# A change to a kernel

A Trainium2 kernel in raw Bass for eight cores. Each change is traced through the code before it is run; then its result is given, and at the end why.

## The inputs

From the reference program:

~~~python
D_MODEL = 1024
BATCH = 1
SEQ = 512
DEPTH = 1
DEC_BATCH = 1
DEC_SEQ = 32
PAST_LEN = 1024
CHUNK = 64
EPS = 1e-6
H_A = 8
Q_LORA = 384
KV_LORA = 256
NOPE = 64
ROPE = 32
V_A = 64
ROPE_THETA = 10000.0
Q_BLOCK = 128
MLA_SCALE = (NOPE + ROPE) ** -0.5
H_B = 8
DH_B = 64
BAND_PREV = 8
BAND = (BAND_PREV + 1) * CHUNK
WINDOW_B = BAND_PREV * CHUNK
REL_CLIP = 256
BAND_SCALE = DH_B ** -0.5
PEER_HEADS = 8
N_KEYS = 128
N_EXPERTS = N_KEYS * N_KEYS
D_KEY = 256
TOPK = 16
PEER_BLOCK = 128
PLE_DIM = 256
IN_SPLITS = (Q_LORA, KV_LORA, ROPE, H_B * DH_B, H_B * DH_B, H_B * DH_B, D_MODEL, D_MODEL)
IN_COLS = sum(IN_SPLITS)
kernel_name = "hybrid_mla_band_peer_stream_step"
_drawn_inputs = setup_inputs
def setup_inputs(seed: int = 0) -> dict:
    key = jax.random.key(seed)
    ks = iter(jax.random.split(key, 40))
    nrm = lambda shape, s=1.0: jax.random.normal(next(ks), shape, jnp.float32) * s
    gain = lambda shape: 1.0 + nrm(shape, 0.05)
    wb = min(WINDOW_B, PAST_LEN)
    return {
        "x_prompt": nrm((BATCH, SEQ, D_MODEL)),
        "x_sample": nrm((DEC_BATCH, DEC_SEQ, D_MODEL)),
        "cache_latent": nrm((DEPTH, DEC_BATCH, PAST_LEN, KV_LORA)),
        "cache_krope": nrm((DEPTH, DEC_BATCH, PAST_LEN, ROPE)),
        "cache_band_k": nrm((DEPTH, DEC_BATCH, wb, H_B, DH_B)),
        "cache_band_v": nrm((DEPTH, DEC_BATCH, wb, H_B, DH_B)),
        "p_prompt": nrm((DEPTH, BATCH, SEQ, PLE_DIM)),
        "p_sample": nrm((DEPTH, DEC_BATCH, DEC_SEQ, PLE_DIM)),
        "g_mix": gain((DEPTH, D_MODEL)),
        "w_in": nrm((DEPTH, D_MODEL, IN_COLS), D_MODEL ** -0.5),
        "g_q_lora": gain((DEPTH, Q_LORA)),
        "g_kv_lora": gain((DEPTH, KV_LORA)),
        "w_uq": nrm((DEPTH, Q_LORA, H_A * (NOPE + ROPE)), Q_LORA ** -0.5),
        "w_uk": nrm((DEPTH, KV_LORA, H_A, NOPE), KV_LORA ** -0.5),
        "w_uv": nrm((DEPTH, KV_LORA, H_A, V_A), KV_LORA ** -0.5),
        "rel_bias": nrm((DEPTH, H_B, 2 * REL_CLIP + 1), 0.1),
        "w_a_proj": nrm((DEPTH, H_A * V_A, D_MODEL), (H_A * V_A) ** -0.5),
        "w_b_proj": nrm((DEPTH, H_B * DH_B, D_MODEL), (H_B * DH_B) ** -0.5),
        "w_out": nrm((DEPTH, D_MODEL, D_MODEL), D_MODEL ** -0.5),
        "g_ffn": gain((DEPTH, D_MODEL)),
        "w_query": nrm((DEPTH, D_MODEL, PEER_HEADS * D_KEY), D_MODEL ** -0.5),
        "sub_keys": nrm((DEPTH, PEER_HEADS, 2, N_KEYS, D_KEY // 2), (D_KEY // 2) ** -0.5),
        "expert_u": nrm((DEPTH, N_EXPERTS, D_MODEL), D_MODEL ** -0.5),
        "expert_v": nrm((DEPTH, N_EXPERTS, D_MODEL), 0.5),
        "g_ple": gain((DEPTH, D_MODEL)),
        "w_ple_gate": nrm((DEPTH, D_MODEL, D_MODEL), D_MODEL ** -0.5),
        "w_ple_proj": nrm((DEPTH, PLE_DIM, D_MODEL), PLE_DIM ** -0.5),
        "g_final": gain((D_MODEL,)),
    }
def setup_inputs(seed=0):
    import zlib
    import numpy as np
    out = dict(_drawn_inputs(seed))
    spreads = {}
    factors = {'g_q_lora': 4.268, 'rel_bias': 3.13, 'g_ple': 6.317}
    for name, (base, spread) in spreads.items():
        noise = np.random.default_rng([zlib.crc32(name.encode()), seed]).standard_normal(out[name].shape)
        drawn = base * np.exp(spread * noise) if base else spread * noise
        out[name] = __import__('jax').numpy.asarray(drawn.astype(out[name].dtype))
    for name, factor in factors.items():
        out[name] = (out[name] * factor).astype(out[name].dtype)
    return out
~~~

## The kernel

This version passes the check below. Parts that the changes do not touch are left out, as marked.

~~~python
from contextlib import ExitStack
import numpy as np
import concourse.bass as bass
from concourse import mybir
F32 = mybir.dt.float32
F32R = mybir.dt.float32r
U32 = mybir.dt.uint32
ALU = mybir.AluOpType
ACT = mybir.ActivationFunctionType
AXX = mybir.AxisListType.X
AXXY = mybir.AxisListType.XY
CORES = 8
P = 128
D = 1024
KD = D // P
SEQ, SAMP, PAST = 512, 32, 1024
T = SEQ + SAMP
H2 = T // 2
CH = SEQ // CORES
OS = SAMP // CORES
R = CH + OS
OWN = SEQ - CH
QL, KVL, NOPE, ROPE = 384, 256, 64, 32
HEADS, PAIRS = 8, 4
NQ, NC = QL // P, KVL // P
LATW = KVL + 2 * ROPE
LATU = KVL + ROPE
LATQ = LATU // 4
MLA_SCALE = float(NOPE + ROPE) ** -0.5
BAND_SCALE = 0.125
WIN = 512
BANDK = WIN + SAMP
MLAK = PAST + SAMP
MLA3 = MLAK // 3
SR = HEADS * OS
NEG = -1e30
REMOVED = -3e38
EPS = 1e-6
TT = 5
KB = PAST // P + 1
NK = 128
TOPK = 16
BUFS = 6
SLOTS, SLOT = 5, 4096
C_IDENT, C_ONES, C_IOTA, C_PAIR, C_PAIRS, C_EPS, C_END = 0, 128, 256, 272, 400, 404, 405
G_MIX, G_Q, G_PLE, G_FFN, G_END = 0, 8, 11, 19, 27
PANELS = [("latent", 1), ("bk", 3), ("cq", 2), ("gate0", 4), ("up", 0), ("gate1", 1), ("bq", 2), ("gate2", 4), ("gate3", 1),
          ("bv", 0), ("mla_cache", 2), ("uv_bias", 4), ("band_cache", 3), ("a_proj", 1), ("b_proj", 0), ("out0", 2),
          ("out1", 4), ("query0", 1), ("query1", 3), ("query2", 0), ("query3", 2), ("ple0", 4)]
SLOT_OF = dict(PANELS)
X_SLOTS = [("up", 0), ("up", 2 * T), ("up", 4 * T), ("latent", KD * LATU)]
USED = {"latent": [("lat_out", 5), ("squared", KD)], "cq": [("cq_out", 1)], "gate0": [("gate_out", 1)], "up": [("qlat_out", 4)],
# ... lines 53 to 56 left out
UNITS = PAIRS + 1
SAMPLE_UNIT = 3
HALF = D // 2
ROUTE_PARTS = 16
EXP_PART = 10
SAMPLE_STEPS = 9
def picks_of(u):
    return SR * TOPK // P if u == SAMPLE_UNIT else TOPK
def pair_of(u):
    return u if u < SAMPLE_UNIT else u - 1
def schedule():
    items = [(u, k) for u in range(UNITS) for k in range(picks_of(u))]
    beside = [[] for _ in items]
    for at, names in [(0, "query_copy 2"), (2, "score 2"), (3, "repeat 1, repeat_copy 1"), (6, "score_copy 2, query 3"),
                      (9, "query_copy 3"), (16, "score 3"), (18, "score_copy 3"), (20, "value 0"), (22, "value_copy 0"),
                      (26, "score 4"), (28, "score_copy 4")]:
        for name in names.split(", "):
            what, u = name.split()
            beside[at].append((what, int(u)))
    for u, first, end in ((1, 0, 8), (2, 9, 19), (3, 19, 30), (4, 31, 42)):
        for j in range(ROUTE_PARTS):
            beside[first + j * (end - first) // ROUTE_PARTS].append(("part", u, j))
    first = items.index((SAMPLE_UNIT + 1, 0))
    for j, k in enumerate((1, 2, 4, 5, 7, 9, 11, 12, 13)):
        beside[first + k].append(("sample", j))
    def both(what, j):
        return [(what, j), (what + "_copy", j)]
    steps = both("query", 0) + [("rows", 0)] + both("score", 0) + [("norm", 0)] + both("repeat", 0)
    for j in range(ROUTE_PARTS):
        steps += {4: [("norm_sum", 0), ("norm_copy", 0)], 7: [("norm_inverse", 0)]}.get(j, []) + [("part", 0, j)]
    steps += both("query", 1) + both("score", 1) + [("query", 2)]
    for item, others in zip(items, beside):
        steps += [("pick",) + item] + others
    return steps
def rows_of(t):
    return P if t < TT - 1 else SAMP
def accumulate(nc, out, pairs):
    n = len(pairs)
    for j, (lhs, rhs) in enumerate(pairs):
        last = nc.tensor.matmul(out, lhs, rhs, start=j == 0, stop=j == n - 1)
    return last
def layer(nc, d):
    with ExitStack() as outer:
        named = {}
        def S(name):
            if name not in named:
                named[name] = outer.enter_context(nc.semaphore(name))
            return named[name]
        def sb(c, name, shape, dtype=F32):
            return c.enter_context(nc.sbuf_tensor(name, shape, dtype))
        ps = outer.enter_context(nc.psum_tensor("banks", [P, 8, 512], F32))
        with ExitStack() as c:
            ring = sb(c, "ring", [P, SLOTS, SLOT])
        ring_low = sb(outer, "ring_low", [P, SLOTS, SLOT], F32R)
# ... lines 111 to 114 left out
        small = sb(outer, "small", [P, 72])
        spare = sb(outer, "spare", [1, 8])
        with ExitStack() as c:
            h_low = sb(c, "h_low", [P, KD, T], F32R)
# ... lines 119 to 134 left out
            with ExitStack() as first:
                lat_high = sb(first, "lat_high", [P, KD, LATU], F32R)
                lat_low = sb(first, "lat_low", [P, KD, LATU], F32R)
            bandK = sb(c, "bandK", [P, PAIRS, T])
# ... lines 139 to 170 left out
        with ExitStack() as c:
# ... lines 172 to 186 left out
            qTS = sb(c, "qTS", [P, 2, HEADS * 36])
            score = sb(c, "score", [P, 2, NK])
            top = sb(c, "top", [P, 2, TOPK])
            at = sb(c, "at", [P, 2, TOPK], U32)
# ... lines 191 to 193 left out
            where = sb(c, "where", [P, TOPK], U32)
            part = sb(c, "part", [P, 2, TOPK], U32)
            partf = sb(c, "partf", [P, 2, TOPK])
            hit = sb(c, "hit", [P, 2, TOPK, TOPK])
# ... lines 198 to 214 left out
        def slot_in(name):
            before = [n for n, s in PANELS[1:] if s == SLOT_OF[name]]
            return S(f"slot_in{SLOT_OF[name]}"), 16 * (before.index(name) + 1)
        def panel(name, k, n, first=0):
            return ring[:, SLOT_OF[name], first:first + k * n].rearrange("p (k n) -> p k n", k=k)
        latw = panel("latent", KD, LATU)
# ... lines 221 to 229 left out
        steps = schedule()
        items = [s[1:] for s in steps if s[0] == "pick"]
        sr = slice(CH, R)
        W_CUT = KD // 2
        def low(name):
            return ring_low[:, SLOT_OF[name], 0:KD * 512].rearrange("p (k n) -> p k n", k=KD)
        def x_of(c):
            return x_in[c // 2][:, c % 2, :]
        def squared(c):
            return square[:, c if c < 2 else 1 + (c - 1) % 3, :]
        B_AT = [(b, slice(j * R, (j + 1) * R)) for b, n in ((2, 4), (3, 2), (4, 2)) for j in range(n)]
        OUT_AT = [(b, slice(j * R, (j + 1) * R)) for b, n in ((6, 4), (7, 2), (0, 1), (1, 1)) for j in range(n)]
        def columns(bank, n, width=R):
            return ps[:, bank, 0:n * width].rearrange("p (m t) -> p m t", m=n)
        def halves(i):
            return slice(i * H2, (i + 1) * H2)
        def unit_rows(j):
            return P if j < PAIRS else SR
        def norm_of(u):
            return small[:, 69:70] if u == SAMPLE_UNIT else small[:, 68:69]
        def routed_rows(u):
            return SR if u == SAMPLE_UNIT else P
        with nc.Block("layer") as block:
            @block.sync
            def _(sp):
                def load(tile, name, sem):
                    sp.dma_start(tile, d[name]).then_inc(S(sem), 16)
                def load_panel(name):
                    before = [n for n, s in PANELS if s == SLOT_OF[name]]
                    if name != before[0]:
                        for sem, value in USED[before[before.index(name) - 1]]:
                            sp.wait_ge(S(sem), value)
                    width = d[name].shape[1]
                    sp.dma_start(ring[:, SLOT_OF[name], 0:width], d[name]).then_inc(slot_in(name)[0], 16)
                load(gain[:, :], "gains", "gain_in")
                latent_rows = d["latent"].rearrange("p (c n) -> p c n", c=KD)
                for i in range(4):
                    sp.dma_start(x_in[i], d["xT"][:, 2 * i:2 * i + 2, :]).then_inc(S(f"x_in{i}"), 16)
                    cut = slice(2 * i, 2 * i + 2)
                    sp.dma_start(latw[:, cut, :], latent_rows[:, cut, 0:LATU]).then_inc(S(f"x_in{i}"), 16)
                load(const[:, :], "consts", "const_in")
                for name in ("bk", "cq", "gate0"):
# ... lines 272 to 321 left out
            def _(pool):
# ... lines 323 to 340 left out
                                            w_high[:, W_CUT:KD, :].bitcast(F32), ALU.subtract).then_inc(S("tail_ready"), 1)
                pool.wait_ge(S("tables_in"), 16 * 3)
                pool.wait_ge(S("bandV_out"), TT)
                nc.gpsimd.tensor_tensor(xgT[:, :, :], xT[:, :, :], gain[:, G_FFN:G_FFN + KD].unsqueeze(2).to_broadcast([P, KD, R]),
                                        ALU.mult).then_inc(S("pool_step"), 1)
                pool.wait_ge(S("hfT_in"), KD)
                nc.gpsimd.memset(qTS[:, :, :], 0.0).then_inc(S("pool_step"), 1)
                nc.gpsimd.tensor_copy(spread[:, :, :].rearrange("p c (a t) -> p c a t", t=OS),
                                      hfT[:, :, CH:R].unsqueeze(2).to_broadcast([P, KD, SR, OS])).then_inc(S("pool_step"), 1)
                for i, (u, k) in enumerate(items):
                    if i >= BUFS:
                        pool.wait_ge(S("expert_used"), i - BUFS + 1)
                    if k == 0:
                        pool.wait_ge(S("idx_ready"), u + 1)
                    which = idxS[:, k:k + 1] if u == SAMPLE_UNIT else idx[:, u, k:k + 1]
                    nc.gpsimd.indirect_dma_start(buf[:, i % BUFS, :], None, d["uv"],
                                                 bass.IndirectOffsetOnAxis(which, 0)).then_inc(S(f"expert_in{i % BUFS}"), 16)
            @block.tensor
            def _(pe):
                def await_panel(name):
                    pe.wait_ge(*slot_in(name))
                def turned(out, tile, n):
                    return nc.tensor.transpose(out, tile, const[0:n, C_IDENT:C_IDENT + n])
                for c in range(KD):
                    pe.wait_ge(S("lat_high_ready"), c // 2 + 1)
                    pe.wait_ge(S("high_ready"), c + 1)
                    for t in range(TT - 1):
                        nc.tensor.matmul(ps[:, 2 + t, 0:LATU], h_high[:, c, t * P:(t + 1) * P], lat_high[:, c, :],
                                         start=c == 0, stop=False)
                    pe.wait_ge(S("low_ready"), c + 1)
                    for t in range(TT - 1):
                        nc.tensor.matmul(ps[:, 2 + t, 0:LATU], h_low[:, c, t * P:(t + 1) * P], lat_high[:, c, :],
                                         start=False, stop=False)
                    pe.wait_ge(S("lat_low_ready"), c // 2 + 1)
                    for t in range(TT - 1):
                        last = nc.tensor.matmul(ps[:, 2 + t, 0:LATU], h_high[:, c, t * P:(t + 1) * P], lat_low[:, c, :],
                                                start=False, stop=c == KD - 1)
                        if c == KD - 1:
                            last.then_inc(S("lat_out"), 1)
                pe.wait_ge(S("tail_ready"), KD)
                for c in range(KD):
                    for a in range(4):
                        last = nc.tensor.matmul(ps[32 * a:32 * a + SAMP, 6, 0:LATQ], h_tail[:, c, SEQ - OWN:T - OWN],
                                                latw[:, c, LATQ * a:LATQ * (a + 1)], start=c == 0, stop=c == KD - 1)
                last.then_inc(S("lat_out"), 1)
                pe.wait_ge(S("const_in"), 16)
                pe.wait_ge(S("squares_added"), KD - 1)
                for j, first, (t0, m) in [(i, 0, (i * P, P)) for i in range(TT - 1)] + [(TT - 1, 32 * a, (SEQ, SAMP)) for a in range(4)]:
                    last = nc.tensor.matmul(ps[first:first + m, 7, 300 + j:301 + j], square[:, 0, t0:t0 + m],
                                            const[:, C_ONES:C_ONES + 1], start=True, stop=True)
                last.then_inc(S("rcol_out"), 1)
                for i in (1, 0):
                    nc.tensor.matmul(ps[:, (0, 7)[i], 0:H2], const[:, C_ONES:C_ONES + P], square[:, 0, halves(i)],
                                     start=True, stop=True).then_inc(S("summed"), 1)
                def two_tiles(bank, at, w, col, rows, start, stop):
                    for n in range(2):
                        last = nc.tensor.matmul(ps[64 * n:64 * n + 64, bank, at], w[:, col + 64 * n:col + 64 * n + 64], rows,
                                                start=start, stop=stop)
                    return last
                def columns_out(bank, w, rows, n, first=0):
                    for m in range(n):
                        for c in range(rows.shape[1]):
                            last = two_tiles(bank, slice(m * R, (m + 1) * R), w[:, c, :], first + m * P, rows[:, c, :],
                                             c == 0, c == rows.shape[1] - 1)
                    return last
                def band_keys(i):
# ... lines 407 to 418 left out
                    for c in range(KD):
                        if i == 0 and c == 0:
                            pe.wait_ge(S("low_ready"), KD + 1)
                        if i == 0 and c == W_CUT:
                            pe.wait_ge(S("tail_ready"), KD + 1)
                        last = nc.tensor.matmul(out, low("bk")[:, c, f], h_high[:, c, t], start=False, stop=c == KD - 1)
                    last.then_inc(S("bandK_out"), 1)
                def gate_columns(i, bank):
                    await_panel(f"gate{i}")
                    columns_out(bank, panel(f"gate{i}", KD, 512), hn, 4).then_inc(S("gate_out"), 1)
                def band_values(t):
                    rows, out = slice(t * P, (t + 1) * P), ps[:, t % 2, :]
                    pe.wait_ge(S("bandV_in"), 4 + max(0, t - 1))
                    if t == 0:
                        pe.wait_ge(S("bandK_in"), 2 * PAIRS)
                        pe.wait_ge(S("high_ready"), KD + 4)
                    for c in range(KD):
                        nc.tensor.matmul(out, h_high[:, c, rows], w_high[:, c, :], start=c == 0, stop=False)
                    for c in range(KD):
                        nc.tensor.matmul(out, h_low[:, c, rows], w_high[:, c, :], start=False, stop=False)
                    for c in range(KD):
                        if t == 0 and c == 0:
                            pe.wait_ge(S("low_ready"), KD + 2)
                        if t == 0 and c == W_CUT:
                            pe.wait_ge(S("tail_ready"), KD + 2)
                        last = nc.tensor.matmul(out, h_high[:, c, rows], low("bv")[:, c, :], start=False, stop=c == KD - 1)
                    last.then_inc(S("bandV_out"), 1)
                def sample_values():
                    await_panel("bv")
                    pe.wait_ge(S("bandK_in"), 2 * PAIRS - 1)
                    w = panel("bv", KD, 512)
                    for c in range(KD):
                        for a in range(4):
                            last = nc.tensor.matmul(ps[32 * a:32 * a + SAMP, 1, 0:P], h_tail[:, c, SEQ - OWN:T - OWN],
                                                    w[:, c, a * P:(a + 1) * P], start=c == 0, stop=c == KD - 1)
                    last.then_inc(S("bandV_out"), 1)
# ... lines 455 to 516 left out
                MLA_BANK = (5, 6, 7, 2)
# ... lines 518 to 543 left out
                def turn_prob(j, bank):
                    for b in range(4):
                        last = turned(ps[:, bank, b * P:(b + 1) * P], prob[:, j, b * P:(b + 1) * P], P)
                    last.then_inc(S("prob_turned"), 1)
# ... lines 548 to 639 left out
                for m in range(KD):
                    for c in range(KD):
                        if m == 0 and c in (0, 4, 6):
                            pe.wait_ge(S("merged"), 1 + max(0, c // 2 - 1))
                        last = two_tiles(*OUT_AT[m], w[m // 4][:, c, :], (m % 4) * P, mergedT[:, c, :], c == 0, c == KD - 1)
                    if m in (3, 5, 6, 7):
                        last.then_inc(S("out_out"), 1)
                def sample_turned(out, tile):
                    return nc.tensor.transpose(out, tile, const[sr, C_IDENT + CH:C_IDENT + R])
                def rows_in(sample):
                    if not sample:
                        pe.wait_ge(S("x_ready"), 4)
                    for c in range(KD // 2):
                        for n in range(2):
                            if sample:
                                out, rows = ps[sr, 4 + n, c * P:(c + 1) * P], xT[:, 4 * n + c, CH:R]
                            else:
                                out, rows = ps[64 * n:64 * n + 64, 0, c * P:(c + 1) * P], xT[:, 4 * n + c, 0:CH]
                            nc.tensor.matmul(out, rows, const[:, C_IDENT:C_IDENT + P], start=c == 0, stop=False)
                def repeat(s):
                    if s:
                        pe.wait_ge(S("rep_in"), 1)
                        pe.wait_ge(S("pool_step"), 10)
                    for c in range(KD):
                        out, ident = ps[:, 4 + c // 4, (c % 4) * P:(c % 4 + 1) * P], const[:, C_IDENT:C_IDENT + P]
                        if s:
                            last = nc.tensor.matmul(out, spread[:, c, :], ident, start=True, stop=True)
                        else:
                            for n in range(2):
                                last = nc.tensor.matmul(out[64 * n:64 * n + 64, :], hfT[:, c, 0:CH], ident, start=True, stop=True)
                    last.then_inc(S("rep_out"), 1)
                def norms():
                    pe.wait_ge(S("x_squared"), 1)
                    for c in range(KD):
                        for n in range(2):
                            nc.tensor.matmul(ps[64 * n:64 * n + 64, 1, 0:1], x_square[:, c, 0:CH], const[:, C_ONES:C_ONES + 1],
                                             start=c == 0, stop=c == KD - 1)
                    for c in range(KD):
                        last = nc.tensor.matmul(ps[:, 1, 4:4 + OS], const[:, C_ONES:C_ONES + P], x_square[:, c, CH:R],
                                                start=c == 0, stop=c == KD - 1)
                    last.then_inc(S("ffn_summed"), 1)
                def query_of(j):
                    await_panel(f"query{j}")
                    w = panel(f"query{j}", KD, 512)
                    if j >= 2:
                        pe.wait_ge(S("qTS_in"), j - 1)
                    for m in range(4):
                        for c in range(KD):
                            if j == 0 and m == 0:
                                pe.wait_ge(S("hfT_in"), c + 1)
                            last = two_tiles(2 + j % 2, slice(m * R, (m + 1) * R), w[:, c, :], m * P, hfT[:, c, :],
                                             c == 0, c == KD - 1)
                    last.then_inc(S("query_out"), 1)
# ... lines 693 to 712 left out
                def value():
                    pe.wait_ge(S("last_in"), 16 * 5)
                    pe.wait_ge(S("ffn_rooted"), 1)
                    for c in range(2):
                        for n in range(2):
                            last = nc.tensor.matmul(ps[64 * n:64 * n + 64, 1, :], pT[:, c, 0:CH], ple_proj[:, c, HALF * n:HALF * (n + 1)],
                                                    start=c == 0, stop=c == 1)
                    last.then_inc(S("ple_value_out"), 1)
# ... lines 721 to 745 left out
                i = 0
                for step in steps:
                    if step[0] == "value":
                        value()
                    elif step[0] == "query":
                        query_of(step[1])
                    elif step[0] == "rows":
                        rows_in(False)
                    elif step[0] == "norm":
                        norms()
                    elif step[0] == "score":
                        scores(step[1])
                    elif step[0] == "repeat":
                        repeat(step[1])
                    elif step[0] == "sample":
                        sample_step(step[1])
                    if step[0] != "pick":
                        continue
                    u, k = step[1:]
                    if u == SAMPLE_UNIT and k == 0:
                        pe.wait_ge(S("rep_in"), 2)
                        rows_in(True)
                    pe.wait_ge(S("diag_ready"), i + 1)
                    for n in range(2):
                        vector = buf[:, i % BUFS, D + HALF * n:D + HALF * (n + 1)]
                        if u == SAMPLE_UNIT:
                            last = nc.tensor.matmul(ps[sr, 4 + n, :], diag[:, i % 4, 0:OS], vector,
                                                    start=False, stop=k == picks_of(u) - 1)
                        else:
                            last = nc.tensor.matmul(ps[64 * n:64 * n + 64, 0, :], diag[:, i % 4, :], vector,
                                                    start=False, stop=i == len(items) - 1)
                    last.then_inc(S("expert_used"), 1)
                    i += 1
                def joined(first, col):
                    pairs = const[:, C_PAIR:C_PAIR + P]
                    accumulate(nc, ps[:, 4, col:col + 1], [(pairs, small[:, first + n:first + n + 1]) for n in range(2)]
                               ).then_inc(S("norm_joined"), 1)
# ... lines 783 to 786 left out
                quarter_of = HALF // 2
                for part in range(2):
                    for i in range(4):
                        if part == 0:
                            pe.wait_ge(S("hpT_in"), i + 1)
                        for c in (i, KD // 2 + i):
                            for n in range(2):
                                last = nc.tensor.matmul(ps[64 * n:64 * n + 64, 2 - part, 0:quarter_of], hpT[:, c, :],
                                                        ple_gate[n][:, c, quarter_of * part:quarter_of * (part + 1)],
                                                        start=c == 0, stop=c == KD - 1)
                        if part == 0 and i == 2:
                            pe.wait_ge(S("ple_squared"), 2)
                            joined(60, 0)
                    last.then_inc(S("ple_out"), 1)
                pe.wait_ge(S("fin_squared"), 2)
                joined(62, 1)
            @block.scalar
            def _(act):
                def copy(out, src, sem, scale=1.0):
                    nc.scalar.activation(out, src, ACT.Copy, scale=scale).then_inc(S(sem), 1)
                count = [0]
                def done(ins):
                    count[0] += 1
                    ins.then_inc(S("scalar_step"), 1)
                def after():
                    act.wait_ge(S("scalar_step"), count[0])
                def copy_step(out, src, scale=1.0):
                    done(nc.scalar.activation(out, src, ACT.Copy, scale=scale))
                def fetch_table(function, col):
                    nc.scalar.activation(spare[0:1, col:col + 1], const[0:1, C_ONES:C_ONES + 1], function)
                def root(out, src, n, sem):
                    nc.scalar.activation(out, src, ACT.Sqrt, bias=const[0:out.shape[0], C_EPS:C_EPS + 1], scale=1.0 / n
                                         ).then_inc(S(sem), 1)
                act.wait_ge(S("gain_in"), 16)
                for i in range(4):
                    act.wait_ge(S(f"x_in{i}"), 32)
                    for c in (2 * i, 2 * i + 1):
                        nc.scalar.activation(h_high[:, c, :], x_of(c), ACT.Copy, scale=gain[:, G_MIX + c:G_MIX + c + 1]
                                             ).then_inc(S("high_ready"), 1)
                        if c % 2 == 0:
                            nc.scalar.activation(lat_high[:, c:c + 2, :], latw[:, c:c + 2, :], ACT.Copy
                                                 ).then_inc(S("lat_high_ready"), 1)
                    for c in (2 * i, 2 * i + 1):
                        if c >= 4:
                            act.wait_ge(S("squares_added"), c - 3)
                        nc.scalar.activation(squared(c), x_of(c), ACT.Square).then_inc(S("squared"), 1)
                act.wait_ge(*slot_in("bk"))
                for cut in (slice(0, W_CUT), slice(W_CUT, KD)):
                    nc.scalar.activation(w_high[:, cut, :], panel("bk", KD, 512)[:, cut, :], ACT.Copy).then_inc(S("high_ready"), 1)
                for n, i in enumerate((1, 0)):
                    act.wait_ge(S("summed"), n + 1)
                    root(rstd[:, i, :], ps[:, (0, 7)[i], 0:H2], D, "rooted")
                root(rcol[:, 0:TT], ps[:, 7, 300:300 + TT], D, "rooted")
                act.wait_ge(S("pool_step"), 1)
                act.wait_ge(S("inverted"), 1)
                for t in range(TT):
                    act.wait_ge(S("lat_out"), t + 1)
                    n = rows_of(t)
                    if t < TT - 1:
                        copy(lat[:, t, :], ps[:, 2 + t, 0:LATU], "lat_in", rcol[:, t:t + 1])
                    else:
                        for a in range(4):
                            r = slice(32 * a, 32 * a + SAMP)
                            part = nc.scalar.activation(lat[0:SAMP, t, LATQ * a:LATQ * (a + 1)], ps[r, 2 + t, 0:LATQ], ACT.Copy,
                                                        scale=rcol[r, t:t + 1])
                        part.then_inc(S("lat_in"), 1)
                    act.wait_ge(S("lat_in"), t + 1)
                    done(nc.scalar.activation(krT[:, 0:KVL], lat[:, t, 0:KVL], ACT.Square, accum_out=small[:, t:t + 1]))
# ... lines 855 to 862 left out
                def sigmoid(i, bank):
                    act.wait_ge(S("gate_out"), i + 1)
                    nc.scalar.activation(gateT[:, i // 2, 4 * (i % 2):4 * (i % 2) + 4, :], columns(bank, 4), ACT.Sigmoid
                                         ).then_inc(S("gate_in"), 1)
# ... lines 867 to 885 left out
                for cut in (slice(0, W_CUT), slice(W_CUT, KD)):
                    nc.scalar.activation(w_high[:, cut, :], panel("bv", KD, 512)[:, cut, :], ACT.Copy).then_inc(S("high_ready"), 1)
                sigmoid(3, 4)
                fetch_table(ACT.Exp, 0)
                def values_in(t):
                    act.wait_ge(S("bandV_out"), t + 2)
                    copy(bandV[:, t, :], ps[:, t % 2, :], "bandV_in", rcol[:, t:t + 1])
# ... lines 893 to 910 left out
                def band_softmax(j):
                    act.wait_ge(S("band_peaked"), j + 1)
                    tile, n = (prob[:, j, :], P) if j < PAIRS else (probS[:, 0:BANDK], SR)
                    nc.scalar.activation(tile, tile, ACT.Exp, bias=small[0:n, 24 + j:25 + j],
                                         accum_out=small[0:n, 32 + j:33 + j]).then_inc(S("band_exp"), 1)
# ... lines 916 to 931 left out
                def sample_step(j):
                    if j in (1, 7):
                        sums, roots = (43, 44) if j == 1 else (46, 47)
                        act.wait_ge(S("sample_added"), 2 if j == 1 else 4)
                        done(nc.scalar.activation(y_sample[sr, :], x[sr, :], ACT.Square, accum_out=small[sr, sums:sums + 1]))
                        after()
# ... lines 938 to 949 left out
                i = 0
                for step in steps:
                    j = step[1]
                    if step[0] == "query_copy":
# ... lines 954 to 959 left out
                    elif step[0] == "score_copy":
                        n = routed_rows(j)
                        act.wait_ge(S("route_scored"), j + 1)
                        if j:
                            act.wait_ge(S("score_free"), j)
                        copy(score[0:n, :, :], ps[0:n, 6 + j % 2, 0:2 * NK].rearrange("p (s k) -> p s k", s=2), "score_in")
                    elif step[0] == "norm_copy":
                        act.wait_ge(S("ffn_sums_in"), 2)
                        root(small[:, 40:42], small[:, 70:72], D, "ffn_rooted")
# ... lines 969 to 975 left out
                    elif step[0] == "sample":
                        sample_step(j)
                    elif step[0] == "part" and step[2] == EXP_PART:
                        n = routed_rows(j)
                        act.wait_ge(S("exp_wanted"), j + 1)
# ... lines 981 to 998 left out
                fetch_table(ACT.Sigmoid, 3)
                act.wait_ge(S("ple_inverted"), 1)
                for n in range(2):
                    cols = slice(HALF // 2 * n, HALF // 2 * (n + 1))
                    act.wait_ge(S("ple_out"), n + 1)
                    nc.scalar.activation(gate2[:, cols], ps[:, 2 - n, 0:HALF // 2], ACT.Sigmoid, scale=small[:, 65:66]
                                         ).then_inc(S("pgate_in"), 1)
                    if n == 1:
                        fetch_table(ACT.Sqrt, 4)
                    act.wait_ge(S("ple_squared"), 2)
                    act.wait_ge(S("ple_added"), n + 1)
                    nc.scalar.activation(square2[:, cols], x2[:, cols], ACT.Square, accum_out=small[:, 62 + n:63 + n]
                                         ).then_inc(S("fin_squared"), 1)
                act.wait_ge(S("norm_joined"), 2)
                root(small[:, 66:67], ps[:, 4, 1:2], D, "fin_rooted")
            @block.vector
            def _(dve):
                tensor_tensor, tensor_scalar, tensor_copy = nc.vector.tensor_tensor, nc.vector.tensor_scalar, nc.vector.tensor_copy
                count = [0]
                def done(ins):
                    count[0] += 1
                    ins.then_inc(S("vector_step"), 1)
                def after():
                    dve.wait_ge(S("vector_step"), count[0])
                dve.wait_ge(S("gain_in"), 16)
                def add_square(c):
                    if c > 1:
                        dve.wait_ge(S("squares_added"), c - 1)
                    dve.wait_ge(S("squared"), c + 1)
                    tensor_tensor(square[:, 0, :], square[:, 0, :], squared(c), ALU.add).then_inc(S("squares_added"), 1)
                for c in range(KD):
                    dve.wait_ge(S("high_ready"), c + 1)
                    nc.vector.scalar_tensor_tensor(h_low[:, c, :], x_of(c), gain[:, G_MIX + c:G_MIX + c + 1],
                                                   h_high[:, c, :].bitcast(F32), ALU.mult, ALU.subtract
                                                   ).then_inc(S("low_ready"), 1)
                    if c % 2 == 0:
                        dve.wait_ge(S("lat_high_ready"), c // 2 + 1)
                        tensor_tensor(lat_low[:, c:c + 2, :], latw[:, c:c + 2, :], lat_high[:, c:c + 2, :].bitcast(F32),
                                      ALU.subtract).then_inc(S("lat_low_ready"), 1)
                    if c >= 2:
                        add_square(c - 1)
                add_square(KD - 1)
                def values_low(name, n):
                    dve.wait_ge(S("high_ready"), KD + n)
                    if name == "bv":
                        dve.wait_ge(S("bandV_out"), 1)
                    tensor_tensor(low(name)[:, 0:W_CUT, :], panel(name, KD, 512)[:, 0:W_CUT, :], w_high[:, 0:W_CUT, :].bitcast(F32),
                                  ALU.subtract).then_inc(S("low_ready"), 1)
                def band_key(i):
                    dve.wait_ge(S("bandK_out"), i + 1)
                    tensor_tensor(bandK[:, i // 2, halves(i % 2)], ps[:, 1 - i % 2, 0:H2], rstd[:, i % 2, :], ALU.mult
                                  ).then_inc(S("bandK_in"), 1)
                values_low("bk", 1)
                dve.wait_ge(S("rooted"), 3)
                nc.vector.reciprocal(rcol[:, 0:TT], rcol[:, 0:TT]).then_inc(S("inverted"), 1)
                nc.vector.reciprocal(rstd[:, 1, :], rstd[:, 1, :]).then_inc(S("inverted"), 1)
                dve.wait_ge(S("inverted"), 2)
                dve.wait_ge(S("tail_ready"), KD)
                tensor_tensor(hn[:, :, :], h_tail[:, :, 0:R], rstd[:, 1, OWN - H2:OWN - H2 + R].unsqueeze(1).to_broadcast([P, KD, R]),
                              ALU.mult).then_inc(S("hn_ready"), 1)
                nc.vector.reciprocal(rstd[:, 0, :], rstd[:, 0, :]).then_inc(S("inverted"), 1)
# ... lines 1060 to 1120 left out
                def latent_peak(j):
                    dve.wait_ge(S("scored"), j + 1)
                    n = unit_rows(j)
                    if j < PAIRS:
                        done(tensor_tensor(prob[:, j, :], ps[:, (5, 6, 7, 2)[j], :], mask[:, :], ALU.add))
                        after()
                    src, axes = (prob[:, j, :], AXX) if j < PAIRS else (ps[0:SR, 2:5, 0:MLA3], AXXY)
                    done(nc.vector.tensor_reduce(small[0:n, 48 + j:49 + j], src, axes, ALU.max, negate=True))
                    after()
                    tensor_scalar(small[0:n, 24 + j:25 + j], small[0:n, 48 + j:49 + j], MLA_SCALE, None, ALU.mult
                                  ).then_inc(S("mla_peaked"), 1)
                def scale(j, tile, prefix):
                    dve.wait_ge(S(f"{prefix}_exp"), j + 1)
                    n = unit_rows(j)
                    done(nc.vector.reciprocal(small[0:n, 54 + j:55 + j], small[0:n, 32 + j:33 + j]))
                    after()
                    tensor_scalar(tile, tile, small[0:n, 54 + j:55 + j], None, ALU.mult).then_inc(S(f"{prefix}_ready"), 1)
# ... lines 1138 to 1148 left out
                def band_peak(j):
# ... lines 1150 to 1159 left out
                    dve.wait_ge(S("biased"), j + 1)
                    nc.vector.tensor_reduce(small[0:n, 24 + j:25 + j], tile, AXX, ALU.max, negate=True).then_inc(S("band_peaked"), 1)
                for j in range(2):
                    band_peak(j)
# ... lines 1164 to 1202 left out
                for n, (first, end) in enumerate(((0, 4), (4, 6), (6, KD))):
                    rows = slice(first, end)
                    dve.wait_ge(S("b_out"), n + 1)
                    done(tensor_tensor(gateT[:, 1, rows, :], gateT[:, 1, rows, :], columns((2, 3, 4)[n], end - first), ALU.mult))
                    after()
                    tensor_tensor(mergedT[:, rows, :], gateT[:, 0, rows, :], gateT[:, 1, rows, :], ALU.add).then_inc(S("merged"), 1)
                dve.wait_ge(S("pool_step"), 8)
                for n, (first, end) in enumerate(((0, 4), (4, 6), (6, 7), (7, KD))):
# ... lines 1211 to 1214 left out
                for n, (first, end) in enumerate(((0, 4), (4, 6), (6, 7), (7, KD))):
                    rows = slice(first, end)
                    tensor_tensor(xT[:, rows, :], xT[:, rows, :], columns((6, 7, 0, 1)[n], end - first), ALU.add
                                  ).then_inc(S("x_ready"), 1)
                def sixteen(lists):
                    for value, spare, tops, index in lists:
                        done(nc.vector.max(tops[:, 0:8], value))
                    yield
                    after()
                    for value, spare, tops, index in lists:
                        done(nc.vector.max_index(index[:, 0:8], tops[:, 0:8], value))
                        done(nc.vector.match_replace(spare, tops[:, 0:8], value, REMOVED))
                    yield
                    after()
                    for value, spare, tops, index in lists:
                        done(nc.vector.max(tops[:, 8:16], spare))
                    yield
                    after()
                    for value, spare, tops, index in lists:
                        done(nc.vector.max_index(index[:, 8:16], tops[:, 8:16], spare))
                    yield
                    after()
                def route(u):
                    n = routed_rows(u)
                    r = slice(0, n)
                    dve.wait_ge(S("score_in"), u + 1)
                    yield from sixteen([(score[r, s, :], rest[r, s, :], top[r, s, :], at[r, s, :]) for s in range(2)])
                    tensor_copy(atf[r], at[r]).then_inc(S("score_free"), 1)
                    done(tensor_tensor(cand[r, :].rearrange("p (a b) -> p a b", a=TOPK),
                                       top[r, 0, :].unsqueeze(2).to_broadcast([n, TOPK, TOPK]),
                                       top[r, 1, :].unsqueeze(1).to_broadcast([n, TOPK, TOPK]), ALU.add))
                    yield
                    after()
                    yield from sixteen([(cand[r, :], left[r, :], best[r, :], where[r, :])])
                    done(tensor_scalar(part[r, 0, :], where[r, :], 4, None, ALU.logical_shift_right))
                    done(tensor_scalar(part[r, 1, :], where[r, :], TOPK - 1, None, ALU.bitwise_and))
                    done(tensor_copy(total[r, 1:2], best[r, 0:1]))
                    yield
                    after()
                    done(tensor_copy(partf[r], part[r]))
                    tensor_scalar(best[r, :], best[r, :], total[r, 1:2], None, ALU.subtract).then_inc(S("exp_wanted"), 1)
                    yield
                    after()
                    done(tensor_tensor(hit[r], partf[r].unsqueeze(3).to_broadcast([n, 2, TOPK, TOPK]),
                                       const[r, C_IOTA:C_IOTA + TOPK].unsqueeze(1).unsqueeze(1).to_broadcast([n, 2, TOPK, TOPK]),
                                       ALU.is_equal))
                    yield
                    dve.wait_ge(S("score_free"), u + 1)
                    after()
                    done(tensor_tensor(hit[r], hit[r], atf[r].unsqueeze(2).to_broadcast([n, 2, TOPK, TOPK]), ALU.mult))
                    yield
                    after()
                    done(nc.vector.tensor_reduce(pick[r], hit[r], AXX, ALU.add))
                    yield
                    after()
                    done(nc.vector.scalar_tensor_tensor(pick[r, 0, :], pick[r, 0, :], float(NK), pick[r, 1, :], ALU.mult, ALU.add))
                    after()
                    if u != SAMPLE_UNIT:
                        tensor_copy(idx[r, u, :], pick[r, 0, :]).then_inc(S("idx_ready"), 1)
                    else:
                        for q in range(4):
                            last = tensor_copy(idxS[q * SR:(q + 1) * SR, :], pick[r, 0, 4 * q:4 * q + 4])
                        last.then_inc(S("idx_ready"), 1)
                    dve.wait_ge(S("exp_done"), u + 1)
                    done(nc.vector.reciprocal(total[r, 0:1], total[r, 0:1]))
                    yield
                    after()
                    done(tensor_scalar(g[r, u, :], pickf[r, :], total[r, 0:1], None, ALU.mult))
                    if u == SAMPLE_UNIT:
                        after()
                        for q in range(4):
                            done(tensor_copy(gS[q * SR:(q + 1) * SR, :], g[r, u, 4 * q:4 * q + 4]))
                    yield
                def weigh(i):
                    u, k = items[i]
                    dve.wait_ge(S("activated"), i + 1)
                    if i >= 4:
                        dve.wait_ge(S("expert_used"), i - 3)
                    pairs, weight = ((const[:, C_PAIR:C_PAIR + CH], g[:, u, k:k + 1]) if u != SAMPLE_UNIT else
                                     (const[:, C_PAIRS:C_PAIRS + OS], gS[:, k:k + 1]))
                    tensor_scalar(diag[:, i % 4, 0:pairs.shape[1]], pairs, act_[:, i % 4:i % 4 + 1], weight, ALU.mult, ALU.mult
                                  ).then_inc(S("diag_ready"), 1)
                def sample_step(j):
                    if j == 0:
                        dve.wait_ge(S("expert_used"), items.index((SAMPLE_UNIT + 1, 0)))
                        for n in range(2):
                            cols = slice(HALF * n, HALF * (n + 1))
                            tensor_copy(x[sr, cols], ps[sr, 4 + n, :]).then_inc(S("sample_added"), 1)
                    if j == 2:
                        dve.wait_ge(S("sample_turned"), 1)
# ... lines 1305 to 1330 left out
                routing = [route(u) for u in range(UNITS)]
                for step in steps:
                    if step[0] == "norm_sum":
                        dve.wait_ge(S("ffn_summed"), 1)
                        tensor_copy(small[:, 70:71], ps[:, 1, 0:1]).then_inc(S("ffn_sums_in"), 1)
                        nc.vector.scalar_tensor_tensor(small[:, 60:64], ps[:, 1, 4:4 + OS], 1.0, const[:, C_PAIRS:C_PAIRS + OS],
                                                       ALU.mult, ALU.mult, accum_out=small[:, 71:72]).then_inc(S("ffn_sums_in"), 1)
                    elif step[0] == "norm_inverse":
                        dve.wait_ge(S("ffn_rooted"), 1)
                        nc.vector.reciprocal(small[:, 68:70], small[:, 40:42]).then_inc(S("ffn_inverted"), 1)
                    elif step[0] == "part":
                        next(routing[step[1]])
                    elif step[0] == "sample":
# ... lines 1344 to 1349 left out
                    if i == 0:
                        dve.wait_ge(S("rep_in"), 1)
                    if step[1] == SAMPLE_UNIT and step[2] == 0:
                        dve.wait_ge(S("rep_in"), 2)
                    row = buf[:, i % BUFS, 0:D]
                    nc.vector.scalar_tensor_tensor(row, row, 1.0, (repS if step[1] == SAMPLE_UNIT else rep)[:, :],
                                                   ALU.mult, ALU.mult, accum_out=pre[:, i % 4:i % 4 + 1]).then_inc(S("dotted"), 1)
                    if waiting is not None:
# ... lines 1358 to 1385 left out
OUTS = {"o_y": [R, D], "o_latent": [R, KVL], "o_krope": [R, ROPE], "o_bk": [P, PAIRS, R], "o_bv": [R, 512],
        "o_kept": [2 * (WIN - SAMP) // CORES, 512]}
def program(nc, shapes):
    d = {n: nc.dram_tensor(f"in_{n}", s, F32, kind="ExternalInput").ap() for n, s in shapes.items()}
    for n, s in OUTS.items():
        d[n] = nc.dram_tensor(n, s, F32, kind="ExternalOutput").ap()
    layer(nc, d)
def kernel(**inputs):
# ... lines 1394 to 1396 left out
    def tiled(w):
        k, n = w.shape
        return w.reshape(k // P, P, n).transpose(1, 0, 2).reshape(P, -1)
    def swapped(w):
        return np.concatenate([w[..., ROPE // 2:], w[..., :ROPE // 2]], -1)
# ... lines 1402 to 1417 left out
    every["cache_krT"] = np.tile(v["cache_krope"][0, 0].T, (4, 1))
# ... lines 1419 to 1430 left out
    for n, a in (("g_ffn", "g_ffn"), ("g_fin", "g_final")):
        every[n] = np.tile(v[a].reshape(1, D), (R, 1))
    every["g_fin2"] = np.repeat(v["g_final"].reshape(2, 1, HALF), CH, 1).reshape(P, HALF)
    every["gkv"] = np.tile(v["g_kv_lora"].reshape(1, KVL), (P, 1))
# ... lines 1435 to 1457 left out
    for core in range(CORES):
# ... lines 1459 to 1461 left out
        rows = np.concatenate([own, ownS])
# ... lines 1463 to 1475 left out
        m["mask"] = np.tile(np.where(later, np.float32(NEG), np.float32(0.0)), (P, 1))
# ... lines 1477 to 1494 left out
    def joined(parts):
        return np.concatenate([p[:CH] for p in parts])[None], np.concatenate([p[CH:] for p in parts])[None]
# ... lines 1497 to 1506 left out
~~~

## The check

Each version is built for the chip and then run in the instruction-level simulator with its race detector on. The run must end, and the outputs must be finite and agree with the reference within bounds. A version can fail by a data race, a semaphore race, a deadlock, NaN or inf, wrong values, a read of memory that it has not written, or a refusal by the build. The simulator fills memory that was never written with NaN and refuses most reads of bytes that still belong to an earlier tile.

## Change 1, to the kernel above

~~~diff
--- before.py
+++ after.py
@@ -81,9 +81,9 @@
         beside[first + k].append(("sample", j))
     def both(what, j):
         return [(what, j), (what + "_copy", j)]
-    steps = both("query", 0) + [("rows", 0)] + both("score", 0) + [("norm", 0)] + both("repeat", 0)
+    steps = both("query", 0) + [("rows", 0)] + both("score", 0) + both("repeat", 0) + [("norm", 0)]
     for j in range(ROUTE_PARTS):
-        steps += {4: [("norm_sum", 0), ("norm_copy", 0)], 7: [("norm_inverse", 0)]}.get(j, []) + [("part", 0, j)]
+        steps += {9: [("norm_copy", 0)], 15: [("norm_sum", 0), ("norm_inverse", 0)]}.get(j, []) + [("part", 0, j)]
     steps += both("query", 1) + both("score", 1) + [("query", 2)]
     for item, others in zip(items, beside):
         steps += [("pick",) + item] + others
@@ -362,7 +362,7 @@
                 def turned(out, tile, n):
                     return nc.tensor.transpose(out, tile, const[0:n, C_IDENT:C_IDENT + n])
                 for c in range(KD):
-                    pe.wait_ge(S("lat_high_ready"), c // 2 + 1)
+                    pe.wait_ge(S("lat_high_ready" if c > 1 else "lat_first_ready"), max(1, c // 2))
                     pe.wait_ge(S("high_ready"), c + 1)
                     for t in range(TT - 1):
                         nc.tensor.matmul(ps[:, 2 + t, 0:LATU], h_high[:, c, t * P:(t + 1) * P], lat_high[:, c, :],
@@ -817,13 +817,15 @@
                 def root(out, src, n, sem):
                     nc.scalar.activation(out, src, ACT.Sqrt, bias=const[0:out.shape[0], C_EPS:C_EPS + 1], scale=1.0 / n
                                          ).then_inc(S(sem), 1)
+                act.wait_ge(S("spare_set"), 1)
+                nc.scalar.activation(spare[0:1, 5:6], spare[0:1, 6:7], ACT.Copy)
                 act.wait_ge(S("gain_in"), 16)
                 for i in range(4):
                     act.wait_ge(S(f"x_in{i}"), 32)
                     for c in (2 * i, 2 * i + 1):
                         nc.scalar.activation(h_high[:, c, :], x_of(c), ACT.Copy, scale=gain[:, G_MIX + c:G_MIX + c + 1]
                                              ).then_inc(S("high_ready"), 1)
-                        if c % 2 == 0:
+                        if c % 2 == 0 and c > 0:
                             nc.scalar.activation(lat_high[:, c:c + 2, :], latw[:, c:c + 2, :], ACT.Copy
                                                  ).then_inc(S("lat_high_ready"), 1)
                     for c in (2 * i, 2 * i + 1):
@@ -1020,7 +1022,10 @@
                     ins.then_inc(S("vector_step"), 1)
                 def after():
                     dve.wait_ge(S("vector_step"), count[0])
+                nc.vector.memset(spare[0:1, 6:7], 0.0).then_inc(S("spare_set"), 1)
                 dve.wait_ge(S("gain_in"), 16)
+                dve.wait_ge(S("x_in0"), 32)
+                tensor_copy(lat_high[:, 0:2, :], latw[:, 0:2, :]).then_inc(S("lat_first_ready"), 1)
                 def add_square(c):
                     if c > 1:
                         dve.wait_ge(S("squares_added"), c - 1)
@@ -1032,7 +1037,7 @@
                                                    h_high[:, c, :].bitcast(F32), ALU.mult, ALU.subtract
                                                    ).then_inc(S("low_ready"), 1)
                     if c % 2 == 0:
-                        dve.wait_ge(S("lat_high_ready"), c // 2 + 1)
+                        dve.wait_ge(S("lat_high_ready" if c > 1 else "lat_first_ready"), max(1, c // 2))
                         tensor_tensor(lat_low[:, c:c + 2, :], latw[:, c:c + 2, :], lat_high[:, c:c + 2, :].bitcast(F32),
                                       ALU.subtract).then_inc(S("lat_low_ready"), 1)
                     if c >= 2:
@@ -1275,9 +1280,9 @@
                         for q in range(4):
                             last = tensor_copy(idxS[q * SR:(q + 1) * SR, :], pick[r, 0, 4 * q:4 * q + 4])
                         last.then_inc(S("idx_ready"), 1)
+                    yield
                     dve.wait_ge(S("exp_done"), u + 1)
                     done(nc.vector.reciprocal(total[r, 0:1], total[r, 0:1]))
-                    yield
                     after()
                     done(tensor_scalar(g[r, u, :], pickf[r, :], total[r, 0:1], None, ALU.mult))
                     if u == SAMPLE_UNIT:
~~~

### Trace

1. Hunks in order.
 - `schedule()`: the PE step `norm` (bank 1, `x_square`) moves behind `repeat 0` (banks 4 and 5). `norm_copy` moves from j=4 to j=9; `norm_sum` (j=4) and `norm_inverse` (j=7) move to j=15.
 - PE, latent loop: chunks 0 and 1 wait on the new `lat_first_ready`, later ones on `lat_high_ready` with value `max(1, c // 2)`.
 - ACT: waits `spare_set`, adds a Copy from `spare` column 6 to column 5, and drops the c=0 cast into `lat_high`.
 - DVE start: memset of `spare[0:1, 6:7]`, wait `x_in0` ≥ 32, and `tensor_copy` into `lat_high[:, 0:2, :]`.
 - DVE `lat_low` wait: same renaming as on PE.
 - `route`: the `yield` moves in front of the `exp_done` wait.

2. Semaphore values for the latent loop. ACT increments `lat_high_ready` at c=2, 4, 6, a total of 3. PE waits: c=0 and c=1 need `lat_first_ready` ≥ 1; c=2, 3 need `lat_high_ready` ≥ 1; c=4, 5 need 2; c=6, 7 need 3. The chunk pairs 2:4, 4:6, 6:8 match increments 1, 2, 3. DVE at c=2, 4, 6 waits 1, 2, 3. No value above 3 is asked for in the printed lines.

3. Does the DVE copy read loaded data? `latw[:, 0:2, :]` arrives by the second DMA of i=0, and both DMAs of that trip add 16 to `x_in0`. `dve.wait_ge(S("x_in0"), 32)` needs both in full, which meets the DMA page's rule that only the full count means landed data. Chunks 0 and 1 of `lat_high` are written by this copy alone.

4. Is the copy's result ordered for DVE itself? The Trainium skill, on VectorE, warns that its DRAIN does not make a same-engine read after write safe. The c=0 subtraction has `dve.wait_ge(... "lat_first_ready" ..., max(1, 0))`, which waits on the copy's own completion.

5. Operand legality: F32 SBUF to F32R SBUF on DVE, shape [P, 2, 288] on both sides. DVE already writes F32R tiles (`h_low`, `lat_low`) from F32 inputs. If its rounding differed from ACT's, `lat_low` would be computed from the actual `lat_high` bits and carry the residual, so the sum stays the same product to high order. The skill does not say how a copy rounds to F32R; this leaves a small value risk only.

6. Can slot 1 be reloaded while the DVE copy still reads `latw`? `USED["latent"]` demands `lat_out` ≥ 5 and `squared` ≥ KD. The copy increments `lat_first_ready`, PE waits for it before its c=0 matmuls, and the `lat_out` increments follow those. The reload is ordered behind the read. `bandK`, which reuses the bytes of `lat_high`, is written by DVE after `bandK_out`, a later PE result that also lies behind the PE reads.

7. `spare` is `[1, 8]`, so columns 5 and 6 fit. Column 6 is written by the memset before ACT reads it, through `spare_set` ≥ 1. Is the name shadowed inside the DVE block? `for value, spare, tops, index in lists` is inside `sixteen`, which has its own scope, so `spare[0:1, 6:7]` reaches the outer tile. The memset waits for nothing, so ACT cannot stall there.

8. `route` yields, counted by hand. First `sixteen`: parts 0 to 3. Part 4: `cand`. Second `sixteen`: parts 5 to 8. Part 9: shift and mask. Part 10: `exp_wanted`. Part 11: `hit` compare. Part 12: multiply. Part 13: reduce. Part 14: `pick`, index and `idx_ready`, then the moved yield. Part 15: `exp_done` wait, reciprocal, `g`, last yield. Sixteen yields for `ROUTE_PARTS = 16`, so `next` never runs out.

9. Does ACT at `norm_copy` block the DVE? ACT stops before part 9 on `ffn_sums_in` ≥ 2, hence its exponential at part 10 for unit 0 has not run. DVE parts 0 to 14 need `score_in` ≥ 1 (given by ACT earlier in its order) and its own `score_free` ≥ 1, nothing else from ACT. It then runs `norm_sum`, giving `ffn_sums_in` = 2. ACT takes the root, `ffn_rooted` = 1, and DVE does `norm_inverse`. Only then does part 15 wait `exp_done` ≥ 1. With the old yield position part 14 would have waited on `exp_done` before `norm_sum`; the moved yield breaks that cycle.

10. Might the exponential need the inverse norm? Its lines after `act.wait_ge(S("exp_wanted"), j + 1)` are left out, so where ACT waits `ffn_inverted` is unseen. If it waits there, `norm_inverse` still precedes the `exp_done` wait on DVE, so no cycle forms. If the exponential reads `small[:, 68:70]` under `exp_wanted` alone, part 10 now signals before the reciprocal and the read would race or see unwritten data. The named semaphore exists for such readers, but the line itself is not printed. This remains the main open risk.

11. PE order: query 0 (bank 2), rows (bank 0), score 0 (bank 6), repeat 0 (banks 4, 5), norm (bank 1), query 1 (bank 3), score 1 (bank 7). Bank 1 was last read by the DVE `xT` addition; `norms()` still waits `x_squared` ≥ 1, and `rows_in(False)` waits `x_ready` ≥ 4 earlier on the same queue. The next writer of bank 1, `value()`, waits `ffn_rooted` ≥ 1, reached only after DVE read the sums. No bank is shared with `repeat`. Could `repeat 0` overtake a reader of banks 4 and 5 for lack of the `x_squared` wait? Bank 4 was read by DVE before the third `merged`, which PE waited for in the out-projection. Bank 5 served `MLA_BANK`, earlier in the DVE order; its later readers are in lines left out. `hfT` is complete through query 0's `hfT_in` waits.

12. `norm_sum` neighbours on DVE: it reads bank 1 and writes columns 70, 71 and scratch 60:64. Part 14 touches none of these. `norm_inverse` reads 40:42 after `ffn_rooted`. In part 15 the reciprocal is followed directly by `after()`, which covers the read of `total[r, 0:1]` in the `g` product.

13. `idx_ready` = 1 now comes before `norm_sum`, so expert DMAs can land earlier, in `buf`. They write `buf[:, 0..5, :]`, and no printed line of the norm path uses `buf`. For units 1 to 4 the `exp_done` wait is only later, and `g` is still written in part 15, before the unit's first pick.

14. Weighing: no fault follows from the printed lines. The riskiest new access is the unit 0 exponential's possible use of `small[:, 68:70]`, now inverted after `exp_wanted`; its `ffn_inverted` wait is unseen. The riskiest printed one, the DVE write of `lat_high`, is closed by `lat_first_ready`. The feared deadlock is closed by the yield before `dve.wait_ge(S("exp_done"), u + 1)`. The forecast is a pass.

Verdict before the run: it passes the check (chance of passing: 83 in 100).

### Result

The version passed the check.

## Why change 1 passed

A near version failed with a semaphore race:

~~~text
SemaphoreRace: Activation (I-2616) increments semaphore 151:lat_high_ready from 1 to 2 and is not ordered after PE (I-451)'s wait for it >= 1, which can be met by DVE (I-3056) (incremented it to 1) and also by this update: on hardware the wait may pass after either.
~~~

From that version to this one:

~~~diff
--- before.py
+++ after.py
@@ -363,5 +363,5 @@
                     return nc.tensor.transpose(out, tile, const[0:n, C_IDENT:C_IDENT + n])
                 for c in range(KD):
-                    pe.wait_ge(S("lat_high_ready"), c // 2 + 1)
+                    pe.wait_ge(S("lat_high_ready" if c > 1 else "lat_first_ready"), max(1, c // 2))
                     pe.wait_ge(S("high_ready"), c + 1)
                     for t in range(TT - 1):
@@ -1026,5 +1026,5 @@
                 dve.wait_ge(S("gain_in"), 16)
                 dve.wait_ge(S("x_in0"), 32)
-                tensor_copy(lat_high[:, 0:2, :], latw[:, 0:2, :]).then_inc(S("lat_high_ready"), 1)
+                tensor_copy(lat_high[:, 0:2, :], latw[:, 0:2, :]).then_inc(S("lat_first_ready"), 1)
                 def add_square(c):
                     if c > 1:
@@ -1038,5 +1038,5 @@
                                                    ).then_inc(S("low_ready"), 1)
                     if c % 2 == 0:
-                        dve.wait_ge(S("lat_high_ready"), c // 2 + 1)
+                        dve.wait_ge(S("lat_high_ready" if c > 1 else "lat_first_ready"), max(1, c // 2))
                         tensor_tensor(lat_low[:, c:c + 2, :], latw[:, c:c + 2, :], lat_high[:, c:c + 2, :].bitcast(F32),
                                       ALU.subtract).then_inc(S("lat_low_ready"), 1)
~~~

The place most open to a break is the first cast into `lat_high`, which moves from ACT to DVE. In the near version the DVE `tensor_copy` and the ACT casts for c = 2, 4, 6 all incremented `lat_high_ready`. PE's wait for `>= 1` was meant for the DVE copy. Nothing ordered ACT's c = 2 cast behind that copy or behind PE's wait, so either engine's increment could satisfy it. The message says this: Activation takes the semaphore from 1 to 2, and the wait can be met by DVE "and also by this update". A pass through ACT's count alone would let PE read `lat_high[:, 0, :]` before the DVE copy had finished.

In this version the copy ends in `.then_inc(S("lat_first_ready"), 1)`. Both readers choose `"lat_high_ready" if c > 1 else "lat_first_ready"` with `max(1, c // 2)`. Each semaphore then has one producing engine: `lat_first_ready` gets one DVE increment, and `lat_high_ready` gets three from ACT, awaited as 1, 2, 3. The deciding rule, that an increment which a wait does not count but which could also meet it must be ordered after that wait or after the increments it counts, is the one the message applies.

The reordered norm steps hold separately: the `yield` placed before `dve.wait_ge(S("exp_done"), u + 1)` lets `norm_sum` and `norm_inverse` run before DVE waits for ACT's exponential; `norm_inverse` itself still waits for ACT's root through `ffn_rooted`.

The trace in hindsight. The forecast was right. Step 2 decided it: one engine per semaphore, with waits 1, 2, 3 against three ACT increments. It counted the values but did not name the mixed-producer race that the split avoids.

Step 6 is right that "PE waits for it before its c=0 matmuls, and the `lat_out` increments follow those"; the code bears this out.

Step 10 rested on left-out lines, the body after `exp_wanted`; the result settles that no race or unwritten read arises there in the simulator. Step 8 also stands: sixteen yields. The rounding doubt of step 5 is settled for the check's bounds only; on the chip it is not run. Step 11's account of bank 5 leaned on partly printed lines.

To carry over. When one of several producing instructions moves to another engine, check that each increment which a wait does not count but which could also meet it is ordered after that wait or after the increments it counts, and that each reader's semaphore name and threshold were recounted.
